# A change to a kernel

A Trainium2 kernel in raw Bass for eight cores. Each change is traced through the code before it is run; then its result is given, and at the end why.

## The inputs

From the reference program:

~~~python
D_MODEL = 1024
BATCH = 1
SEQ = 1024
DEPTH = 1
ATT_HEADS = 16
ATT_KV_HEADS = 4
ATT_HEAD_DIM = 64
ATT_WINDOW = 128
ATT_BLOCK = 128
ROPE_THETA = 10000.0
MLSTM_HEADS = 4
MLSTM_V_DIM = D_MODEL // MLSTM_HEADS
MLSTM_QK_DIM = MLSTM_V_DIM // 2
MLSTM_CHUNK = 128
MLSTM_CONV = 4
D_FF = 2816
RMS_EPS = 1e-5
ATT_Q_W = ATT_HEADS * ATT_HEAD_DIM
ATT_KV_W = ATT_KV_HEADS * ATT_HEAD_DIM
ML_QK_W = MLSTM_HEADS * MLSTM_QK_DIM
ML_V_W = MLSTM_HEADS * MLSTM_V_DIM
SPLITS = (ATT_Q_W, ATT_KV_W, ATT_KV_W, ML_QK_W, ML_QK_W, ML_V_W, ML_V_W,
          MLSTM_HEADS, MLSTM_HEADS, D_MODEL, D_MODEL)
IN_PROJ_W = sum(SPLITS)
kernel_name = "hybrid_swa_sink_mlstm_macaron"
_drawn_inputs = setup_inputs
def setup_inputs(seed: int = 0) -> dict:
    key = jax.random.key(seed)
    ks = jax.random.split(key, 24)
    f32 = jnp.float32
    def nrm(k, shape, scale):
        return jax.random.normal(k, shape, f32) * scale
    def gain(k, shape):
        return 1.0 + 0.02 * jax.random.normal(k, shape, f32)
    L = DEPTH
    return {
        "x": jax.random.normal(ks[0], (BATCH, SEQ, D_MODEL), f32),
        "ffn1_norm": gain(ks[1], (L, D_MODEL)),
        "ffn1_w_gate": nrm(ks[2], (L, D_MODEL, D_FF), D_MODEL ** -0.5),
        "ffn1_w_up": nrm(ks[3], (L, D_MODEL, D_FF), D_MODEL ** -0.5),
        "ffn1_w_down": nrm(ks[4], (L, D_FF, D_MODEL), D_FF ** -0.5),
        "mix_norm": gain(ks[5], (L, D_MODEL)),
        "w_in": nrm(ks[6], (L, D_MODEL, IN_PROJ_W), D_MODEL ** -0.5),
        "b_i": nrm(ks[7], (L, MLSTM_HEADS), 0.1),
        "b_f": jnp.linspace(3.0, 6.0, MLSTM_HEADS, dtype=f32)[None, :] + nrm(ks[8], (L, MLSTM_HEADS), 0.1),
        "attn_sinks": nrm(ks[9], (L, ATT_HEADS), 1.0),
        "conv_w": nrm(ks[10], (L, MLSTM_CONV, 2 * ML_QK_W), MLSTM_CONV ** -0.5),
        "conv_b": nrm(ks[11], (L, 2 * ML_QK_W), 0.01),
        "head_norm": gain(ks[12], (L, ML_V_W)),
        "w_att": nrm(ks[13], (L, ATT_Q_W, D_MODEL), ATT_Q_W ** -0.5),
        "w_mlstm": nrm(ks[14], (L, ML_V_W, D_MODEL), ML_V_W ** -0.5),
        "w_out": nrm(ks[15], (L, D_MODEL, D_MODEL), D_MODEL ** -0.5),
        "ffn2_norm": gain(ks[16], (L, D_MODEL)),
        "ffn2_w_gate": nrm(ks[17], (L, D_MODEL, D_FF), D_MODEL ** -0.5),
        "ffn2_w_up": nrm(ks[18], (L, D_MODEL, D_FF), D_MODEL ** -0.5),
        "ffn2_w_down": nrm(ks[19], (L, D_FF, D_MODEL), D_FF ** -0.5),
        "final_norm": gain(ks[20], (D_MODEL,)),
    }
def setup_inputs(seed=0):
    import zlib
    import numpy as np
    out = dict(_drawn_inputs(seed))
    spreads = {}
    factors = {'ffn1_norm': 5.741,
     'mix_norm': 5.124,
     'b_i': 64.0,
     'attn_sinks': 64.0,
     'conv_b': 64.0,
     'head_norm': 176.139,
     'ffn2_norm': 27.091,
     'final_norm': 25.673}
    for name, (base, spread) in spreads.items():
        noise = np.random.default_rng([zlib.crc32(name.encode()), seed]).standard_normal(out[name].shape)
        drawn = base * np.exp(spread * noise) if base else spread * noise
        out[name] = __import__('jax').numpy.asarray(drawn.astype(out[name].dtype))
    for name, factor in factors.items():
        out[name] = (out[name] * factor).astype(out[name].dtype)
    return out
~~~

## The kernel

This version passes the check below. Parts that the changes do not touch are left out, as marked.

~~~python
from contextlib import ExitStack
import numpy as np
import concourse.bass as bass
from concourse import mybir
from concourse.alu_op_type import AluOpType as ALU
ACT = mybir.ActivationFunctionType
F32 = mybir.dt.float32
F32R = mybir.dt.float32r
CORES = 8
P = 128
D = 1024
S = 1024
KT = D // P
HALF = 512
F = 2816
FT = F // P
PAIRS = FT // 2
# ... lines 18 to 25 left out
OWN = slice(S - P, S)
# ... lines 27 to 34 left out
KH = KT // 2
# ... lines 36 to 44 left out
UNIT_OF = {pj: n for n, pj in enumerate(SEQ)}
BLOCK_OF = {"11": 1, "12": 2, "21": 3, "22": 4, "11 again": 1, "12 again": 2, 1: 1, 2: 2, 4: 4, 5: 5, 6: 1, 7: 3, 3: 2}
WARM = 7
DOWN_ORDER = (4, 5, 7, 6, 1, 3, 2)
# ... lines 49 to 56 left out
ALL_TOKENS, EARLY, LATE = slice(0, S), slice(0, HALF), slice(HALF, S)
# ... lines 58 to 60 left out
U_GATES = FFN_UNITS
U_KM = U_GATES + 1
U_QM = U_KM + 1
U_MIX = U_QM + MH
U_KV = U_MIX + MH - 1 + KT
U_O = U_KV + KT // 2
U_GA = U_O + KT
U_V = U_GA + KT
U_ATT = U_V + KT
U_GM = U_ATT + KT
U_ML = U_GM + KT
# ... lines 72 to 77 stand in the diff
RAW, MID_RAW, KEYS_RAW, LATE_RAW, STATE_RAW, LAST_RAW = 4, 2, 1, 4, 2, 4
KEYS_SLOT = RAW + MID_RAW
LATE_SLOT = KEYS_SLOT + KEYS_RAW
STATE_SLOT = LATE_SLOT + LATE_RAW
LAST_SLOT = STATE_SLOT + STATE_RAW
MERGE_SLOT = LAST_SLOT + LAST_RAW
HEADS_SLOT = MERGE_SLOT + 1
GAIN_SLOT = HEADS_SLOT + 2
DECAY_SLOT = GAIN_SLOT + 1
HEAD_GAIN_SLOT = DECAY_SLOT + 1
RAW_SLOTS = HEAD_GAIN_SLOT + 1
SLOTS, MID_SLOTS, LATE_SLOTS = 3, 2, 4
AHEAD = 5
# ... lines 91 to 113 left out
def slots_of_units(*groups, last=None):
    slots, last = {}, dict(last or {})
    for n in range(FFN_UNITS, N_UNITS):
# ... lines 117 to 164 left out
def hybrid_chunk(nc, up_stream, down_stream, w_stream, x_rows, x_t, cols, ident_d, sinks, rope_d, mask_d, mask_big, chunk_mask,
                 head_gain, final_gain, hidden_d, out):
    with ExitStack() as ctx:
# ... lines 168 to 207 left out
        w_hi = [at_w(f"w_hi{i}", [P, D], F32R) for i in range(SLOTS)]
        w_lo = [at_w(f"w_lo{i}", [P, D], F32R) for i in range(SLOTS)]
# ... lines 210 to 229 left out
        small = {n: keep(n, [P, MH]) for n in ("dn", "rn", "hss", "hroot", "hr", "hs", "scl")}
        one = {n: keep(n, [P, 1]) for n in ("ss2", "ss3", "turn2", "root2", "r2", "s2", "rstd2", "turn")}
# ... lines 232 to 266 left out
        def tiles_at(name, *offsets):
            return [region(at, keep_base)(f"{name}{i}", [P, D]) for i, at in enumerate(offsets)]
# ... lines 269 to 274 left out
        hid_raw = [t for i, at in enumerate((h_base + 6 * tile_bytes, h_base + 7 * tile_bytes, m_base + tile_bytes, m_base))
                   for take in [region(at, keep_base)] for t in [take(f"hid_raw{2 * i + h}", [P, HALF]) for h in range(2)]]
        hid_in = [region(at, keep_base)(f"hid_in{i}", [P, 2, HALF], F32R)
                  for i, at in enumerate((m_base + 2 * tile_bytes, extra_base, extra_base + tile_bytes, c_base))]
# ... lines 279 to 295 left out
        w_hi += [at_h(f"w_hi_mid{i}", [P, D], F32R) for i in range(MID_SLOTS)]
        w_lo += [at_h(f"w_lo_mid{i}", [P, D], F32R) for i in range(MID_SLOTS)]
# ... lines 298 to 349 left out
        x2 = at_ra("x2", [P, D])
        o_t = at_ra("o_t", [P, D])
# ... lines 352 to 354 left out
        f_hi = at_x("f_hi", [P, FT, P], F32R)
        f_lo = at_x("f_lo", [P, FT, P], F32R)
        sil = [at_x(f"sil{i}", [P, HALF]) for i in range(2)]
        hid = [at_x(f"hid{i}", [P, HALF]) for i in range(2)]
        at_h = region(h_base, m_base)
        w_hi += [at_h(f"w_hi_late{i}", [P, D], F32R) for i in range(LATE_SLOTS)]
        w_lo += [at_h(f"w_lo_late{i}", [P, D], F32R) for i in range(LATE_SLOTS)]
        at_m = region(m_base, w_base)
        w_raw += [at_m(f"w_raw_late{i}", [P, D]) for i in range(LATE_RAW)]
        for i, tile in enumerate((lo_tile + 2, lo_tile + 3, hi_tile + 4, hi_tile + 5, lo_tile + 4, lo_tile + 5)):
            w_raw.append(over_window(tile)(f"w_raw_last{i}", [P, D]))
        for i, tile in enumerate((lo_tile + 0, hi_tile + 6, hi_tile + 7, lo_tile + 6, lo_tile + 7, lo_tile + 1)):
            w_raw.append(over_window(tile)(f"w_raw_read{i}", [P, D]))
        ps = [e(nc.psum_tensor(f"ps{i}", [P, S], F32)) for i in range(4)]
# ... lines 369 to 379 left out
        (s_whi, s_wlo, s_unit) = [sem(n) for n in ("s_whi", "s_wlo", "s_unit")]
# ... lines 381 to 383 left out
        b = {n: sem("b_" + n) for n in (
# ... lines 385 to 393 left out
            "y_turned", "y_hi", "y_lo", "x2", "x2_squares", "token_root", "token_rstd", "x2_turned",
            "x2_hi", "x2_lo", "silu2", "hid", "hid_turned", "f_hi", "f_lo", "x3", "x3_squares", "x3_sum",
            "x3_gained", "out_a", "out_b", "stored", "dve_step")}
        split_slots = slots_of_units((SLOTS, -1, 0, N_UNITS), (MID_SLOTS, -1, U_QM, U_KV + 2),
                                     (LATE_SLOTS, -1, U_V + 3, N_UNITS),
                                     last={n % SLOTS: n for n in range(ALL_UNITS - 3, ALL_UNITS)})
        raw_slots = slots_of_units((RAW, -1, 0, N_UNITS), (MID_RAW, -1, U_QM + 2, U_KV + 2),
                                   (KEYS_RAW, -1, U_O + 4, U_OUT),
                                   (LATE_RAW, U_V + 6, U_V + 7, N_UNITS), (STATE_RAW, U_ATT + 2, U_ATT + 3, N_UNITS),
                                   (LAST_RAW, U_GA + 6, U_GA + 7, U_ATT, U_GM + 7, U_GM + 8, N_UNITS),
                                   (1, U_O + 5, U_O + 6, U_GM + 4), (2, U_V + 2, U_V + 3, U_GM),
                                   (1, U_V + 2, U_V + 3, U_D2), (1, U_ATT + 5, U_ATT + 6, N_UNITS),
                                   (1, U_ATT, U_ATT + 1, N_UNITS))
        def slot(n):
            return split_slots[n]
# ... lines 409 to 430 left out
        def done(n):
            if n < UP_UNITS:
                return s_unit, n + 1
            if n < ALL_UNITS:
                i, u = divmod(n - UP_UNITS, DOWN_GROUPS)
                return s_unit, UP_UNITS + PAIRS * i + min(2 * u + 2, PAIRS)
            return s_unit, UP_UNITS + PAIRS * len(DOWN_ORDER) + n - ALL_UNITS + 1
# ... lines 438 to 443 left out
        def load_unit(sp, n):
# ... lines 445 to 460 left out
            elif RAW <= raw(n) < KEYS_SLOT:
                sp.wait_ge(*done(ALL_UNITS - 1))
# ... lines 463 to 467 left out
            elif raw(n) >= STATE_SLOT:
                sp.wait_ge(*done(U_V + KT - 1))
            elif raw(n) >= LATE_SLOT:
                sp.wait_ge(*done(U_V + KT // 2 - 1))
            sp.dma_start(w_raw[raw(n)][:], w_stream[n - FFN_UNITS]).then_inc(s_w[raw(n)], 16)
        def split_hi(act, n):
            act.wait_ge(s_w[raw(n)], 16 * loads[n])
            if split_before[n] is not None:
                act.wait_ge(*done(split_before[n]))
            elif slot(n) < SLOTS:
                act.wait_ge(*done(ALL_UNITS - 1 - (ALL_UNITS - 1 - slot(n)) % SLOTS))
            elif SLOTS <= slot(n) < SLOTS + MID_SLOTS:
                act.wait_ge(*done(ALL_UNITS - 1))
            elif slot(n) >= SLOTS + MID_SLOTS:
                act.wait_ge(b["kh_step"], STEPS)
            nc.scalar.copy(w_hi[slot(n)][:], w_raw[raw(n)][:]).then_inc(s_whi, 1)
# ... lines 484 to 489 left out
        def split_lo(dve, n):
            dve.wait_ge(s_whi, n + 1)
            nc.vector.tensor_tensor(w_lo[slot(n)][:], w_raw[raw(n)][:], w_hi[slot(n)][:].bitcast(F32),
                                    ALU.subtract).then_inc(s_wlo, 1)
# ... lines 494 to 496 left out
        def dve_splits(dve, first, end):
            for n in range(first, end):
                split_lo(dve, n)
        def ready(pe, n):
            pe.wait_ge(s_wlo, n + 1)
        def products(pe, n, targets, ks=D_ORDER, last=True):
# ... lines 503 to 508 left out
            if last:
                mm.then_inc(s_unit, 1)
# ... lines 511 to 513 left out
        def row_products(pe, n, o, hi, lo, k, last):
# ... lines 515 to 519 left out
            mm.then_inc(s_unit, 1)
        def pair_products(pe, n, o, hi, lo, k0, last):
            for kk in range(2):
                k = k0 + kk
                for i, (a, wt) in enumerate(((hi, w_hi), (lo, w_hi), (hi, w_lo))):
                    mm = nc.tensor.matmul(o, a[:, k, :], wt[slot(n)][:, kk * HALF:(kk + 1) * HALF],
                                          start=(k == 0 and i == 0), stop=(k == last and i == 2))
            mm.then_inc(s_unit, 1)
# ... lines 528 to 531 left out
        def pe_square_sums(pe):
            pe.wait_ge(s_acc, len(NORM_STEPS))
            for j in range(KT):
                mm = nc.tensor.matmul(ps[2][:, j:j + 1], sqacc[:, j * P:(j + 1) * P], ones[:], start=True, stop=True,
                                      skip_group_check=True)
# ... lines 537 to 544 left out
        def act_norm(act, j):
# ... lines 546 to 548 left out
            nc.scalar.activation(ra_hi[:, d, t], x[:, d, t], ACT.Copy, scale=col[:, g:g + 1]).then_inc(s_ahi, 1)
            if j == 0:
                nc.scalar.activation(sqacc[:], x[:, d, :], ACT.Square).then_inc(s_acc, 1)
            else:
# ... lines 553 to 555 left out
                nc.scalar.activation(squares_at(j), x[:, d, t], ACT.Square).then_inc(s_sq, 1)
# ... lines 557 to 571 left out
        def dve_square_sum(dve, j):
# ... lines 573 to 575 left out
            nc.vector.tensor_tensor(sqacc[:, t], sqacc[:, t], squares_at(j), ALU.add).then_inc(s_acc, 1)
        def dve_rsqrt(dve, out_t, rec, sv, root_t, ss, inv_n, step, tally):
            nc.vector.reciprocal(rec, root_t).then_inc(step, 1)
            nc.vector.tensor_scalar(sv, ss, inv_n, EPS, ALU.mult, ALU.add).then_inc(step, 1)
# ... lines 580 to 584 left out
            nc.vector.tensor_scalar(sv, sv, -0.5, 1.5, ALU.mult, ALU.add).then_inc(step, 1)
            dve.wait_ge(step, tally.up())
            return nc.vector.tensor_tensor(out_t, rec, sv, ALU.mult)
        def dve_token_rsqrt(dve, norm, tally):
            step = b["dve_step"]
            rec, sv = one["r2"][:], one["s2"][:]
            nc.vector.tensor_scalar(sv, one["ss2"][:], 1.0 / D, EPS, ALU.mult, ALU.add).then_inc(step, 1)
            dve.wait_ge(b["token_root"], norm)
            nc.vector.reciprocal(rec, one["root2"][:]).then_inc(step, 1)
# ... lines 594 to 596 left out
            nc.vector.tensor_scalar(sv, sv, -0.5, 1.5, ALU.mult, ALU.add).then_inc(step, 1)
            dve.wait_ge(step, tally.up())
            nc.vector.tensor_tensor(one["rstd2"][:], rec, sv, ALU.mult).then_inc(b["token_rstd"], 1)
# ... lines 600 to 638 left out
        def window_hi(act, n):
# ... lines 640 to 654 left out
            if n >= SLOTS:
                act.wait_ge(*done(n - SLOTS))
            src, width = left_operand(n)
            nc.scalar.copy(w_hi[n % SLOTS][:, 0:width], src[:, 0:width]).then_inc(s_whi, 1)
        def window_lo(dve, n):
# ... lines 660 to 663 left out
            nc.vector.tensor_tensor(w_lo[n % SLOTS][:, 0:width], src[:, 0:width],
                                    w_hi[n % SLOTS][:, 0:width].bitcast(F32), ALU.subtract).then_inc(s_wlo, 1)
        def dve_s1(dve, p):
# ... lines 667 to 671 left out
            nc.vector.tensor_tensor(raw_tile(p, 5)[:], raw_tile(p, 3)[:], raw_tile(p, 4)[:],
                                    ALU.add).then_inc(f["w_sum"], 1)
# ... lines 674 to 693 left out
        def stored(engine, p, *products):
            for k in [store_of(p, j) for j in products]:
                engine.wait_ge(s_store[k % STORE_SLOTS], 16 * (k // STORE_SLOTS + 1))
        def act_m1_out(act, p):
            act.wait_ge(s_unit, UNIT_OF[p, 1] + 1)
# ... lines 699 to 706 left out
        def act_m6_out(act, p):
            act.wait_ge(s_unit, UNIT_OF[p, 6] + 1)
# ... lines 709 to 715 left out
        def act_m5_out(act, p):
            act.wait_ge(s_unit, UNIT_OF[p, 5] + 1)
# ... lines 718 to 722 left out
        def dve_plain(dve, p, c):
            half = int(c[1]) - 1
            dve.wait_ge(s_unit, len(PLAIN_UNITS) * p + PLAIN_DONE[c])
# ... lines 726 to 749 left out
        def dve_c11(dve, p):
            dve.wait_ge(*taken(p, "m1"))
            dve.wait_ge(s_unit, UNIT_OF[p, 2] + 1)
            nc.vector.tensor_tensor(gu11[p][:], gu11[p][:], two(ps[1]), ALU.add).then_inc(f["c"], 1)
        def dve_c22(dve, p):
            dve.wait_ge(*taken(p, "m5"))
            dve.wait_ge(s_unit, UNIT_OF[p, 7] + 1)
            nc.vector.tensor_tensor(gu22[p][:], gu22[p][:], two(chain(p)), ALU.add).then_inc(f["c"], 1)
        def dve_c12(dve, p):
            dve.wait_ge(*taken(p, "m6"))
            dve.wait_ge(s_unit, UNIT_OF[p, 3] + 1)
            nc.vector.tensor_tensor(gu12[p][:], gu12[p][:], two(ps[2]), ALU.add).then_inc(f["c"], 1)
# ... lines 762 to 770 left out
        def act_gate21(act, p):
            act.wait_ge(s_unit, UNIT_OF[p, 4] + 1)
# ... lines 773 to 845 left out
        def act_squares(act, t):
            act.wait_ge(s_x[t], 32)
            nc.scalar.activation(rows_in[t][:], rows_in[t][:], ACT.Square,
                                 accum_out=ss1[t // KH][:, t % KH:t % KH + 1]).then_inc(s_sq, 1)
# ... lines 850 to 924 left out
        def up_product(pe, n):
# ... lines 926 to 936 left out
            mm.then_inc(s_unit, 1)
        def plain_product(pe, p, at):
# ... lines 939 to 958 left out
            if last:
                mm.then_inc(s_unit, 1)
# ... lines 961 to 1168 left out
        def sp_store(sp, p, j):
            k = store_of(p, j)
            source, value = hidden_of(p, j)
# ... lines 1172 to 1174 left out
            sp.dma_start(hidden_d[j - 1, p], source).then_inc(s_store[k % STORE_SLOTS], 16)
# ... lines 1176 to 1282 left out
        def hidden_hi(act, n):
            for k in hidden_range(n):
                act.wait_ge(s_hid[k % HIDDEN_SLOTS], 16 * (k // HIDDEN_SLOTS + 3))
                if k >= SPLIT_SLOTS:
                    act.wait_ge(s_unit, UP_UNITS + k - SPLIT_SLOTS + 1)
                elif k == 0:
                    act.wait_ge(*done(UNIT_OF[PAIRS - 1, 7]))
# ... lines 1290 to 1298 left out
        def pe_down(pe):
            for n in range(UP_UNITS, ALL_UNITS):
# ... lines 1301 to 1311 left out
                for p in range(2 * u, min(2 * u + 2, PAIRS)):
# ... lines 1313 to 1315 left out
                    for m in range(KH):
                        w = slice(p % 2 * HALF + m * P, p % 2 * HALF + (m + 1) * P)
                        for a, (wt, hl) in enumerate(((w_hi, 0), (w_hi, 1), (w_lo, 0))):
                            mm = nc.tensor.matmul(down_out(i, m), wt[n % SLOTS][:, w], h[:, hl, :],
                                                  start=(p == 0 and a == 0), stop=(p == PAIRS - 1 and a == 2),
                                                  skip_group_check=True)
                    mm.then_inc(s_unit, 1)
        def both_halves(t):
            return t.rearrange("p (h t) -> p h t", h=2)
        def dve_add(dve, target, i, m, wide):
            source = down_out(i, m)
            if wide:
                source, target = source.unsqueeze(1).to_broadcast([P, 2, HALF]), both_halves(target)
            nc.vector.scalar_tensor_tensor(target, source, 0.5, target, ALU.mult, ALU.add).then_inc(s_xadd, 1)
        def dve_adds(dve, i, m):
            j = DOWN_ORDER[i]
            lo, hi = slice(0, HALF), slice(HALF, S)
            if m == 0:
                dve.wait_ge(s_unit, UP_UNITS + PAIRS * (i + 1))
# ... lines 1335 to 1406 left out
        def sp_down_raw(sp, what, u):
            tile = (raw_a, raw_b, raw_c, raw_d)[what][u]
            quarter = (3, 2, 0, 1)[what]
            if what == 0:
                sp.wait_ge(*(done(UNIT_OF[PAIRS - 1, 1]) if u < 4 else (s_wlo, UP_UNITS)))
            else:
                if what == 1:
                    sp.wait_ge(*done(UNIT_OF[PAIRS - 1, 2 if u < 4 else 3]))
                elif what == 2:
                    sp.wait_ge(*done(UP_UNITS - 1))
                else:
                    sp.wait_ge(*done(UNIT_OF[PAIRS - 1, 5]))
# ... lines 1419 to 1421 left out
        def sp_hidden(sp, k):
# ... lines 1423 to 1427 left out
            elif k < 4:
                sp.wait_ge(*done(UNIT_OF[PAIRS - 1, 6]))
            else:
                sp.wait_ge(*done(UNIT_OF[PAIRS - 1, 7]))
            stored = store_of(p, DOWN_ORDER[i])
            sp.wait_ge(s_store[stored % STORE_SLOTS], 16 * (stored // STORE_SLOTS + 1))
# ... lines 1434 to 1495 left out
        def pe_project(pe):
# ... lines 1497 to 1516 left out
            gates(D_ORDER[KH:], EARLY).then_inc(s_unit, 1)
# ... lines 1518 to 1522 left out
            keys(D_ORDER[KH + 2:], early).then_inc(s_unit, 1)
            for c in range(MH):
# ... lines 1525 to 1539 left out
                mm.then_inc(s_unit, 1)
# ... lines 1541 to 1557 left out
            for u in range(KT // 2):
# ... lines 1559 to 1568 left out
                mm.then_inc(s_unit, 1)
# ... lines 1570 to 1588 left out
        def turn_window(pe, s):
# ... lines 1590 to 1598 left out
            for i, o in enumerate(turned(s)):
                for t in range(2):
                    k, block = 2 * p + t, slice(c * P, (c + 1) * P)
                    source = ra[:, i, k, block].bitcast(F32) if p == 0 else window_sum[k][:, block]
                    mm = nc.tensor.transpose(o[:, t * P:(t + 1) * P], source, ident[:])
            mm.then_inc(b["h_cols"], 1)
        def pe_state(pe):
# ... lines 1606 to 1647 left out
            def state(k):
# ... lines 1649 to 1656 left out
                mm.then_inc(s_unit, 1)
# ... lines 1658 to 1745 left out
        def act_attention(act, at):
# ... lines 1747 to 1752 left out
            for i in range(HALF_GROUPS):
                a = i % 2
                if at == scores_at(i) + 1:
                    act.wait_ge(b["neg_max"], i + 1)
                    for bb in range(2):
                        h = 2 * i + bb
                        p = sm[a][:, bb * 2 * P:(bb + 1) * 2 * P]
                        nc.scalar.activation(p, p, ACT.Exp, bias=nm[:, h:h + 1], scale=HD ** -0.5,
                                             accum_out=rs[:, h:h + 1]).then_inc(b["exp"], 1)
# ... lines 1762 to 1773 left out
        def dve_attention(dve, at):
            step = b["dve_step"]
            for i in reversed(range(HALF_GROUPS)):
                a = i % 2
                q = slice(2 * i, 2 * i + 2)
                if at == scores_at(i):
# ... lines 1780 to 1783 left out
                    for bb in range(2):
                        h, c = 2 * i + bb, slice(bb * 2 * P, (bb + 1) * 2 * P)
                        nc.vector.tensor_tensor_reduce(sm[a][:, c], att_bank(i)[:, c], mk[:], 1.0, sink8[:, h:h + 1],
                                                       ALU.add, ALU.max, mx[:, h:h + 1]).then_inc(b["masked"], 1)
# ... lines 1788 to 1790 left out
                    nc.vector.tensor_tensor(sn[:, q], sinkc[:, q], nm[:, q], ALU.add).then_inc(b["sink_less_max"], 1)
                if at == scores_at(i) + 2:
                    dve.wait_ge(b["exp"], 3 * (i + 1))
                    nc.vector.tensor_tensor(rd[:, q], rs[:, q], es[:, q], ALU.add).then_inc(step, 1)
# ... lines 1795 to 1809 left out
        def act_project(act):
            act_splits(act, U_QM, U_QM + MH - 1)
            act_root2(act)
            act.wait_ge(*done(U_GATES))
# ... lines 1814 to 1846 left out
            nc.scalar.activation(yq[:], yq[:], ACT.Copy, scale=float(DK) ** -0.5).then_inc(b["queries"], 1)
# ... lines 1848 to 1863 left out
            act.wait_ge(*done(U_KV - 1))
# ... lines 1865 to 1881 left out
            act.wait_ge(*done(U_O - 1))
# ... lines 1883 to 1895 left out
        def act_state(act):
# ... lines 1897 to 1901 left out
            for s in range(STEPS):
# ... lines 1903 to 1925 left out
                for gate, n in ((sg_o, U_O), (sg_a, U_GA)):
                    if gate_unit(s) == n + KT - 1:
                        act.wait_ge(b["own_lo"], 1)
                        act.wait_ge(*done(n + KT - 1))
# ... lines 1930 to 1946 left out
            act.wait_ge(*done(U_V + KT - 1))
# ... lines 1948 to 1952 left out
        def conv(dve, dst, src, first, c, kind):
            t0 = C_CONV + (2 * c + kind) * 5
            dve.wait_ge(b["first_tap"], convs.n // 3 + 1)
            for t in (2, 1, 0):
                if t < 2:
                    dve.wait_ge(b["conv"], convs.n)
                nc.vector.scalar_tensor_tensor(dst, src(first + t), col[:, t0 + t:t0 + t + 1], dst, ALU.mult,
                                               ALU.add).then_inc(b["conv"], 1)
                convs.up()
        def dve_project(dve):
# ... lines 1963 to 1967 left out
            nc.vector.tensor_tensor(rz[:], ps[0][0:32 + MH, :], r_tt[:], ALU.add).then_inc(b["evacuated"], 1)
# ... lines 1969 to 1973 left out
            nc.vector.tensor_scalar(rz_f, rz_f, col[32:32 + MH, C_BF:C_BF + 1], None,
                                    ALU.add).then_inc(b["gate_biased"], 1)
            dve.wait_ge(s_const2, 16 * N_CONST2)
            nc.vector.scalar_tensor_tensor(chunk(rz_i), chunk(rz_i), col[0:MH, C_BI:C_BI + 1],
                                           cmask[:, 1, :].unsqueeze(2).to_broadcast([MH, NB, P]), ALU.add,
                                           ALU.add).then_inc(step, 1)
# ... lines 1980 to 1984 left out
            def keys_out(c):
                dve.wait_ge(*done(km_unit(c)))
# ... lines 1987 to 1993 left out
            def queries_out(c):
                dve.wait_ge(*done(U_QM + c))
                nc.vector.tensor_copy(zqm[:, c, :], qm_out(c)[:, 1]).then_inc(step, 1)
                dve.wait_ge(step, steps.up())
                nc.vector.tensor_tensor(zqm[:, c, :], qm_out(c)[:, 0], zqm[:, c, :], ALU.add).then_inc(step, 1)
# ... lines 1999 to 2002 left out
            split_lo(dve, km_unit(1))
# ... lines 2004 to 2006 left out
            dve_splits(dve, q_unit(0), q_unit(1) + 1)
            queries_out(2)
            queries_out(3)
            split_lo(dve, km_unit(2))
# ... lines 2011 to 2016 left out
            nc.vector.tensor_tensor_scan(r_b[:], r_d[:], r_f[:], 0.0, ALU.mult, ALU.add).then_inc(step, 1)
# ... lines 2018 to 2024 left out
            nc.vector.tensor_tensor_scan(m_rows[:], r_shift[:], rows[0:MH, :], 0.0, ALU.add,
                                         ALU.max).then_inc(b["rows"], 1)
            keys_out(1)
            dve_splits(dve, q_unit(2), km_unit(3) + 1)
            keys_conv(1)
            dve.wait_ge(b["rows"], 1)
            nc.vector.tensor_tensor(r_mp[:], m_rows[:, S - P - 1:S - P], r_ends[:, PRE - 1:PRE],
                                    ALU.add).then_inc(step, 1)
            nc.vector.tensor_copy(r_e[:, PRE - 1:PRE], r_ends[:, PRE - 1:PRE]).then_inc(step, 1)
            dve.wait_ge(step, steps.up(2))
            for c in reversed(range(PRE - 1)):
                nc.vector.tensor_tensor(r_e[:, c:c + 1], r_e[:, c + 1:c + 2], r_ends[:, c:c + 1],
                                        ALU.add).then_inc(step, 1)
# ... lines 2038 to 2040 left out
            nc.vector.tensor_tensor(chunk(rows[32:32 + MH, :])[:, 0:PRE, :], chunk(rows[0:MH, :])[:, 0:PRE, :],
                                    r_e[:].unsqueeze(2).to_broadcast([MH, PRE, P]), ALU.add).then_inc(step, 1)
# ... lines 2043 to 2046 left out
            nc.vector.tensor_tensor(rows[96:96 + MH, OWN], m_rows[:, OWN], r_b[:, OWN], ALU.add).then_inc(b["rows"], 1)
            nc.vector.tensor_scalar(sink8[:], sinkc[:], HD ** 0.5, None, ALU.mult).then_inc(step, 1)
            steps.up()
            dve_splits(dve, q_unit(4), q_unit(5) + 1)
            keys_out(2)
            dve_splits(dve, q_unit(6), q_unit(7) + 1)
            keys_conv(2)
            keys_out(3)
            dve_splits(dve, U_KV, U_KV + 2)
# ... lines 2056 to 2059 left out
            dve_splits(dve, U_KV + 2, U_KV + 4)
            for c in range(4):
                dve_weigh(dve, c)
                if c == 1:
                    split_lo(dve, U_O)
# ... lines 2065 to 2084 left out
        def pool_rows(pool):
            chunk = lambda t: t.rearrange("h (c l) -> h c l", l=P)
            pool.wait_ge(*done(ALL_UNITS - 1))
# ... lines 2088 to 2094 left out
        def pool_keys(pool):
            for c in range(PRE):
                pool.wait_ge(b["keys_weighed"], c + 1)
                pool.wait_ge(b["key_sum"], c + 1)
                nc.gpsimd.tensor_tensor(ksum[:], ksum[:], kwf[c % 2][:], ALU.add).then_inc(b["key_sum"], 1)
        def dve_rope_q(dve, half):
# ... lines 2101 to 2116 left out
            nc.vector.tensor_tensor(zh, zh, th, ALU.add).then_inc(b["q_rope"], 1)
        def dve_rope_k(dve, t):
# ... lines 2119 to 2134 left out
            nc.vector.tensor_tensor(kdup[:, t], zk3.unsqueeze(2).to_broadcast([P, KV_HEADS, 2, HD]),
                                    kt.rearrange("p j a d -> p j (a d)").unsqueeze(2)
                                    .to_broadcast([P, KV_HEADS, 2, HD]), ALU.add).then_inc(b["k_rope"], 1)
# ... lines 2138 to 2147 left out
        def dve_add_parts(dve, k):
            dve.wait_ge(b["own_hi"], 1)
            dve.wait_ge(*done(U_O - 1))
            t = slice(0, S - P)
            nc.vector.tensor_tensor(window_sum[k][:, t], ra_hi[:, k, t].bitcast(F32),
                                    ra_lo[:, k, t].bitcast(F32), ALU.add).then_inc(s_added, 1)
        def dve_state(dve):
# ... lines 2155 to 2159 left out
            for s in range(STEPS):
# ... lines 2161 to 2170 left out
                if gate_split(LO_STEPS, s) is not None and s % 3 == 0:
                    split_lo(dve, gate_split(LO_STEPS, s))
# ... lines 2173 to 2179 left out
                if gate_split(LO_STEPS, s) is not None and s % 3 != 0:
                    split_lo(dve, gate_split(LO_STEPS, s))
                if s % PRE == PRE - 1:
                    take_sums(s // PRE)
                if s in V_SPLITS:
                    split_lo(dve, U_V + V_SPLITS.index(s))
            for k in range(KT):
                dve_attention(dve, STEPS + k)
                dve_splits(dve, *value_splits(k))
                if k == 1:
                    dve.wait_ge(b["spread"], 1)
                    nc.vector.tensor_tensor(dmt[:].rearrange("p (h l) -> p h l", h=MH),
                                            ps[1][:, HALF:].rearrange("p (h l) -> p h l", h=MH),
                                            mbig[:].unsqueeze(1).to_broadcast([P, MH, P]),
                                            ALU.add).then_inc(b["decay_masked"], 1)
# ... lines 2195 to 2205 left out
        def pe_own(pe):
# ... lines 2207 to 2232 left out
            def pairs(unit, o, hi, lo, half, us):
                for u in range(*us):
                    n = unit(half, u)
                    ready(pe, n)
                    pair_products(pe, n, o[:, half * HALF:(half + 1) * HALF], hi, lo, 2 * u, KT - 1)
# ... lines 2238 to 2242 left out
            def turn_x2(half):
                pe.wait_ge(b["x2"], half + 1)
                pe.wait_ge(*((b["x2_lo"], 4) if half else (b["y_lo"], 2)))
                for t in range(4 * half, 4 * half + 4):
                    mm = nc.tensor.transpose(x2_turned(t), x2[:, t * P:(t + 1) * P], ident[:])
# ... lines 2248 to 2263 left out
            def turn_hidden(blk):
                pe.wait_ge(b["hid"], blk + 1)
                if blk >= 2:
                    pe.wait_ge(b["f_lo"], blk - 1)
# ... lines 2268 to 2290 left out
            for u in range(KT // 2):
                n = f2_unit(F2_BLOCKS, u)
                ready(pe, n)
                for kk in range(2):
                    k = 2 * u + kk
                    for i, (a, wt) in enumerate(((x2_hi, w_hi), (x2_lo, w_hi), (x2_hi, w_lo))):
                        for t in range(2):
                            w0 = (2 * kk + t) * F2_REST
                            mm = nc.tensor.matmul(o[:, t * HALF:t * HALF + F2_REST], a[:, k, :],
                                                  wt[slot(n)][:, w0:w0 + F2_REST],
                                                  start=(k == 0 and i == 0), stop=(k == KT - 1 and i == 2))
                mm.then_inc(s_unit, 1)
            turn_hidden(F2_BLOCKS - 1)
            for half in range(2):
                for u in range(FT // 2):
                    if half == 0 and u == 2:
                        turn_hidden(F2_BLOCKS)
                    if half == 0 and u % 2 == 0:
# ... lines 2309 to 2315 stand in the diff
            nc.scalar.copy(nd[:].rearrange("p h v -> p (h v)"), ps[1][:]).then_inc(b["nd"], 1)
            act_splits(act, U_GM + 1, U_GM + 2)
            act.wait_ge(b["rn"], 1)
            act.wait_ge(b["nd"], 1)
            for h in range(MH):
                nc.scalar.activation(hm[:, h, :], nd[:, h, :], ACT.Square, scale=small["rn"][:, h:h + 1],
                                     accum_out=small["hss"][:, h:h + 1]).then_inc(b["squares"], 1)
            split_hi(act, U_GM + 2)
            act.wait_ge(b["squares"], MH)
            nc.scalar.activation(small["hroot"][:], small["hss"][:], ACT.Sqrt, bias=col[:, C_EPS:C_EPS + 1],
                                 scale=1.0 / DV).then_inc(b["h_root"], 1)
# ... lines 2327 to 2330 left out
            act.wait_ge(*done(U_GM + KT - 1))
# ... lines 2332 to 2336 left out
            def take_x2(half):
                act.wait_ge(b["x2_turned"], half + 1)
                for t in range(4 * half, 4 * half + 4):
                    g = C_GAIN + 2 * KT + t
                    nc.scalar.activation(x2_hi[:, t, :], x2_turned(t), ACT.Copy,
# ... lines 2342 to 2350 left out
            act.wait_ge(b["x2"], 2)
            nc.scalar.activation(ym[:], x2[:], ACT.Square, accum_out=one["ss2"][:]).then_inc(b["x2_squares"], 1)
            act_splits(act, U_F2 + 7, U_F2 + 9)
            act.wait_ge(b["x2_squares"], 1)
            nc.scalar.activation(one["root2"][:], one["ss2"][:], ACT.Sqrt, bias=col[:, C_EPS:C_EPS + 1],
                                 scale=1.0 / D).then_inc(b["token_root"], 1)
            nxt = U_F2 + 9
            for blk in range(F2_BLOCKS + 1):
                width = HALF if blk < F2_BLOCKS else F2_REST
                last = f2_last(blk)
                act_splits(act, nxt, last + AHEAD)
                nxt = last + AHEAD
                if blk >= 2:
                    act.wait_ge(b["hid"], blk - 1)
                act.wait_ge(*done(last))
                act.wait_ge(b["token_rstd"], 1)
                nc.scalar.activation(sil[blk % 2][:, 0:width], ps[2 + blk % 2][:, 0:width], ACT.Silu,
                                     scale=one["rstd2"][:]).then_inc(b["silu2"], 1)
                if blk >= 1:
                    act_hidden(act, blk - 1)
            act_splits(act, nxt, U_D2 + AHEAD)
# ... lines 2372 to 2389 stand in the diff
            return o, slice(4 * blk, 4 * blk + tiles)
        def act_hidden(act, blk):
            o, f = hidden_tiles(blk)
            act.wait_ge(b["hid_turned"], blk + 1)
            nc.scalar.copy(f_hi[:, f, :].rearrange("p t q -> p (t q)"), o).then_inc(b["f_hi"], 1)
        def dve_hidden_lo(dve, blk):
            o, f = hidden_tiles(blk)
            dve.wait_ge(b["f_hi"], blk + 1)
            nc.vector.tensor_tensor(f_lo[:, f, :].rearrange("p t q -> p (t q)"), o,
                                    f_hi[:, f, :].rearrange("p t q -> p (t q)").bitcast(F32),
                                    ALU.subtract).then_inc(b["f_lo"], 1)
        def dve_own(dve):
            step = b["dve_step"]
            dve_splits(dve, U_ATT + 6, U_GM + 1)
            dve.wait_ge(b["den"], 1)
            den = ps[0][:, 0:MH]
            nc.vector.tensor_tensor(small["dn"][:], den, cb[:, PRE, 3, :], ALU.max).then_inc(step, 1)
            dve.wait_ge(step, steps.up())
            nc.vector.scalar_tensor_tensor(small["dn"][:], den, -1.0, small["dn"][:], ALU.mult,
                                           ALU.max).then_inc(step, 1)
            dve.wait_ge(step, steps.up())
            nc.vector.reciprocal(small["rn"][:], small["dn"][:]).then_inc(b["rn"], 1)
            dve_splits(dve, U_GM + 1, U_GM + 3)
            dve.wait_ge(b["h_root"], 1)
            dve_rsqrt(dve, small["scl"][:], small["hr"][:], small["hs"][:], small["hroot"][:], small["hss"][:],
                      1.0 / DV, step, steps).then_inc(step, 1)
            dve.wait_ge(step, steps.up())
            nc.vector.tensor_tensor(small["scl"][:], small["scl"][:], small["rn"][:],
                                    ALU.mult).then_inc(b["h_scale"], 1)
            dve_splits(dve, U_GM + 3, U_GM + 6)
            dve.wait_ge(*done(U_ATT + KT - 1))
# ... lines 2421 to 2423 left out
            dve_splits(dve, U_GM + 6, U_ML + 1)
# ... lines 2425 to 2428 left out
            def merge(half):
                c = slice(half * HALF, (half + 1) * HALF)
                dve.wait_ge(*done(ml_unit(half, 3)))
# ... lines 2432 to 2435 left out
                nc.vector.tensor_tensor(y[:, c], y[:, c], ym[:, c], ALU.add).then_inc(b["y"], 1)
            def merge_lo(half):
                dve.wait_ge(b["y_hi"], half + 1)
                t = slice(4 * half, 4 * half + 4)
# ... lines 2440 to 2443 left out
            def residual(half):
                c = slice(half * HALF, (half + 1) * HALF)
                dve.wait_ge(*done(out_unit(half, 3)))
                nc.vector.tensor_tensor(x2[:, c], ps[0][:, c], x1t[:, c], ALU.add).then_inc(b["x2"], 1)
# ... lines 2448 to 2454 left out
            dve_splits(dve, U_ML + 1, U_OUT - 1)
            merge(0)
            dve_splits(dve, U_OUT - 1, U_OUT + 1)
            merge_lo(0)
            dve_splits(dve, U_OUT + 1, U_OUT + 3)
            merge(1)
            dve_splits(dve, U_OUT + 3, U_OUT + 5)
            merge_lo(1)
            dve_splits(dve, U_OUT + 5, U_F2)
            residual(0)
            split_lo(dve, U_F2)
            x2_low(0)
            residual(1)
            dve_splits(dve, U_F2 + 1, U_F2 + 5)
            x2_low(1)
            dve_splits(dve, U_F2 + 5, U_F2 + 9)
# ... lines 2471 to 2474 left out
            for blk in range(F2_BLOCKS + 1):
                width = HALF if blk < F2_BLOCKS else F2_REST
                last = f2_last(blk)
                dve_splits(dve, nxt, last + AHEAD)
                nxt = last + AHEAD
                if blk >= 2:
                    dve.wait_ge(b["hid_turned"], blk - 1)
                dve.wait_ge(b["silu2"], blk + 1)
                nc.vector.scalar_tensor_tensor(hid[blk % 2][:, 0:width], ps[2 + blk % 2][:, HALF:HALF + width],
                                               one["rstd2"][:], sil[blk % 2][:, 0:width], ALU.mult,
                                               ALU.mult).then_inc(b["hid"], 1)
                if blk >= 1:
# ... lines 2487 to 2515 stand in the diff
            pool.wait_ge(s_hgain, 16)
            nc.gpsimd.tensor_tensor(sg_o[:], sg_o[:], hgain[:], ALU.mult).then_inc(b["gated_gain"], 1)
            pool.wait_ge(b["h_scale"], 1)
            pool.wait_ge(b["squares"], MH)
            pool.wait_ge(b["gated_gain"], 1)
            nc.gpsimd.tensor_tensor(hm[:], nd[:], small["scl"][:].unsqueeze(2).to_broadcast([P, MH, DV]),
                                    ALU.mult).then_inc(b["h"], 1)
            pool.wait_ge(b["h"], 1)
            hh = hm[:].rearrange("p h v -> p (h v)")
            nc.gpsimd.tensor_tensor(hh, hh, sg_o[:], ALU.mult).then_inc(b["h_gated"], 1)
        block = e(nc.Block())
        @block.sync
        def _(sp):
            sp_up(sp)
            sp_down(sp)
            for n in range(U_GATES, U_F2):
                if n == U_V:
                    sp.wait_ge(b["kh_step"], PRE)
                    sp.wait_ge(b["own_lo"], 1)
                    sp.dma_start(hgain[:], head_gain).then_inc(s_hgain, 16)
                load_unit(sp, n)
            for n in range(U_F2, N_UNITS):
                if n == U_D2 + FT // 2:
# ... lines 2539 to 2548 stand in the diff
            pe.wait_ge(s_ones, 1)
            pe_up(pe)
            pe_down(pe)
            pe_project(pe)
            pe_state(pe)
            pe_own(pe)
        @block.scalar
        def _(act):
            act_up(act)
            act_down(act)
# ... lines 2559 to 2581 left out
    both = np.stack([g, u])
# ... lines 2583 to 2599 left out
def ffn_chunk_stream(gate, up, down):
    blocks = []
    for blk in range(F2_BLOCKS):
        c = slice(blk * HALF, (blk + 1) * HALF)
        blocks.append(row_tiles(np.concatenate([gate[:, c], up[:, c]], axis=1)))
    blocks[0:2] = [blk[r:r + 4] for r in (0, 4) for blk in blocks[0:2]]
    c = slice(F2_BLOCKS * HALF, F)
# ... lines 2607 to 2634 left out
    before = np.where(m > l, 0.0, -BIG)
# ... lines 2636 to 2638 left out
    for core in range(CORES):
# ... lines 2640 to 2660 left out
~~~

## The check

Each version is built for the chip and then run in the instruction-level simulator with its race detector on. The run must end, and the outputs must be finite and agree with the reference within bounds. A version can fail by a data race, a semaphore race, a deadlock, NaN or inf, wrong values, a read of memory that it has not written, or a refusal by the build. The simulator fills memory that was never written with NaN and refuses most reads of bytes that still belong to an earlier tile.

## Change 1, to the kernel above

~~~diff
--- before.py
+++ after.py
@@ -72,6 +72,10 @@
 U_OUT = U_ML + KT
 U_F2 = U_OUT + KT
 F2_BLOCKS = F // HALF
+LAST_PARTS = (slice(0, HALF), slice(HALF, HALF + HALF // 2), slice(HALF + HALF // 2, D))
+QUARTER_WIDTH = HALF // 2
+ACT_OUT = slice(0, 3 * P)
+DVE_OUT = slice(3 * P, D)
 F2_REST = F - F2_BLOCKS * HALF
 U_D2 = U_F2 + KT * F2_BLOCKS + KT // 2
 N_UNITS = U_D2 + FT
@@ -2309,7 +2313,19 @@
                         pe.wait_ge(b["f_lo"], u // 2 + 1)
                     n = U_D2 + FT // 2 * half + u
                     ready(pe, n)
-                    pair_products(pe, n, ps[0][:, half * HALF:(half + 1) * HALF], f_hi, f_lo, 2 * u, FT - 1)
+                    if n < N_UNITS - 1:
+                        pair_products(pe, n, ps[0][:, half * HALF:(half + 1) * HALF], f_hi, f_lo, 2 * u,
+                                      FT - 1 - 2 * half)
+            for q in range(2):
+                for kk in range(2):
+                    k, w = FT - 2 + kk, kk * HALF + q * QUARTER_WIDTH
+                    for i, (a, wt) in enumerate(((f_hi, w_hi), (f_lo, w_hi), (f_hi, w_lo))):
+                        mm = nc.tensor.matmul(last_out(q), a[:, k, :], wt[slot(N_UNITS - 1)][:, w:w + QUARTER_WIDTH],
+                                              start=(kk == 0 and i == 0), stop=(kk == 1 and i == 2))
+                mm.then_inc(s_unit, 1)
+        last_sums = one["ss3"][:], small["hss"][:, 0:1], one["ss2"][:]
+        def last_out(q):
+            return ps[2][:, q * HALF:q * HALF + QUARTER_WIDTH]
         def act_own(act):
             act_splits(act, U_ATT + 6, U_GM + 1)
             act.wait_ge(b["num"], 1)
@@ -2372,18 +2388,21 @@
             act_hidden(act, F2_BLOCKS)
             act_splits(act, U_D2 + AHEAD, N_UNITS)
             nc.scalar.activation(one["turn2"][:], ones[:], ACT.Sqrt)
-            for half in range(2):
-                c = slice(half * HALF, (half + 1) * HALF)
-                act.wait_ge(b["x3"], half + 1)
-                nc.scalar.activation(sil[half][:], x2[:, c], ACT.Square,
-                                     accum_out=one["ss2" if half else "ss3"][:]).then_inc(b["x3_squares"], 1)
+            for i, c in enumerate(LAST_PARTS):
+                act.wait_ge(b["x3"], (1, 3, 4)[i])
+                if i == 2:
+                    act.wait_ge(b["x3_squares"], 1)
+                nc.scalar.activation(sil[i % 2][:, 0:c.stop - c.start], x2[:, c], ACT.Square,
+                                     accum_out=last_sums[i]).then_inc(b["x3_squares"], 1)
             act.wait_ge(b["x3_sum"], 1)
             nc.scalar.activation(one["root2"][:], one["ss2"][:], ACT.Sqrt, bias=col[:, C_EPS:C_EPS + 1],
                                  scale=1.0 / D).then_inc(b["token_root"], 1)
             act.wait_ge(b["x3_gained"], 1)
             act.wait_ge(b["token_rstd"], 2)
-            nc.scalar.activation(o_t[:, 0:HALF], o_t[:, 0:HALF], ACT.Copy,
+            nc.scalar.activation(o_t[:, ACT_OUT], o_t[:, ACT_OUT], ACT.Copy,
                                  scale=one["rstd2"][:]).then_inc(b["out_a"], 1)
+            act.wait_ge(b["out_a"], 1)
+            act.dma_start(out[:, ACT_OUT], o_t[:, ACT_OUT]).then_inc(b["stored"], 16)
         def hidden_tiles(blk):
             tiles = 4 if blk < F2_BLOCKS else F2_REST // P
             o = ps[1][:, (blk % 2) * HALF:(blk % 2) * HALF + tiles * P]
@@ -2487,29 +2506,36 @@
                     dve_hidden_lo(dve, blk - 1)
             dve_splits(dve, nxt, U_D2 + AHEAD)
             dve_hidden_lo(dve, F2_BLOCKS)
-            dve_splits(dve, U_D2 + AHEAD, N_UNITS - 1)
-            def last_residual(half):
-                c = slice(half * HALF, (half + 1) * HALF)
-                dve.wait_ge(*done(U_D2 + FT // 2 * (half + 1) - 1))
-                nc.vector.scalar_tensor_tensor(x2[:, c], ps[0][:, c], 0.5, x2[:, c], ALU.mult,
-                                               ALU.add).then_inc(b["x3"], 1)
-            def last_gained(half):
-                c = slice(half * HALF, (half + 1) * HALF)
-                dve.wait_ge(b["x3"], half + 1)
+            dve_splits(dve, U_D2 + AHEAD, N_UNITS)
+            def last_residual(i):
+                if i < 2:
+                    c, source = slice(i * HALF, (i + 1) * HALF), ps[0][:, i * HALF:(i + 1) * HALF]
+                    dve.wait_ge(*done(U_D2 + FT // 2 * (i + 1) - 1 - i))
+                else:
+                    c, source = LAST_PARTS[i - 1], last_out(i - 2)
+                    dve.wait_ge(s_unit, done(N_UNITS - 1)[1] + i - 2)
+                    dve.wait_ge(b["x3"], 2)
+                nc.vector.scalar_tensor_tensor(x2[:, c], source, 0.5, x2[:, c], ALU.mult, ALU.add).then_inc(b["x3"], 1)
+            def last_gained(i):
+                c = LAST_PARTS[i]
+                dve.wait_ge(b["x3"], (1, 3, 4)[i])
                 dve.wait_ge(s_gain, 16)
                 nc.vector.tensor_tensor(o_t[:, c], x2[:, c], gain[:, c], ALU.mult).then_inc(b["x3_gained"], 1)
             last_residual(0)
-            split_lo(dve, N_UNITS - 1)
             last_gained(0)
-            last_residual(1)
-            last_gained(1)
-            dve.wait_ge(b["x3_squares"], 2)
-            nc.vector.tensor_tensor(one["ss2"][:], one["ss2"][:], one["ss3"][:], ALU.add).then_inc(b["x3_sum"], 1)
+            for i in range(1, len(LAST_PARTS)):
+                if i == 1:
+                    last_residual(1)
+                last_residual(i + 1)
+                last_gained(i)
+            dve.wait_ge(b["x3_squares"], 3)
+            nc.vector.scalar_tensor_tensor(one["ss2"][:], last_sums[0], last_sums[1], last_sums[2], ALU.add,
+                                           ALU.add).then_inc(b["x3_sum"], 1)
             dve.wait_ge(b["x3_sum"], 1)
             dve_token_rsqrt(dve, 2, steps)
             dve.wait_ge(b["token_rstd"], 2)
-            dve.wait_ge(b["x3_gained"], 2)
-            nc.vector.tensor_scalar(o_t[:, HALF:], o_t[:, HALF:], one["rstd2"][:], None,
+            dve.wait_ge(b["x3_gained"], 3)
+            nc.vector.tensor_scalar(o_t[:, DVE_OUT], o_t[:, DVE_OUT], one["rstd2"][:], None,
                                     ALU.mult).then_inc(b["out_b"], 1)
         def pool_own(pool):
             pool.wait_ge(b["gate_sigmoids"], 1)
@@ -2539,10 +2565,8 @@
                     sp.wait_ge(s_wlo, last_raw[GAIN_SLOT] + 1)
                     sp.dma_start(gain[:], final_gain).then_inc(s_gain, 16)
                 load_unit(sp, n)
-            for half in range(2):
-                c = slice(half * HALF, (half + 1) * HALF)
-                sp.wait_ge(b["out_b" if half else "out_a"], 1)
-                sp.dma_start(out[:, c], o_t[:, c]).then_inc(b["stored"], 16)
+            sp.wait_ge(b["out_b"], 1)
+            sp.dma_start(out[:, DVE_OUT], o_t[:, DVE_OUT]).then_inc(b["stored"], 16)
             sp.wait_ge(b["stored"], 32)
         @block.tensor
         def _(pe):
~~~

### Trace

1. The diff, hunk by hunk.
- Constants: `LAST_PARTS` = 0:512, 512:768, 768:1024; `QUARTER_WIDTH` = 256; `ACT_OUT` = 0:384; `DVE_OUT` = 384:1024.
- `pe_own`: the last unit leaves `ps[0]` and goes to `ps[2]` in two quarters, each incrementing `s_unit`. `last_sums` and `last_out` are new.
- `act_own`: three squares instead of two, over `sil`, `ss3`, `hss[:, 0:1]` and `ss2`; a 384-wide scale; a store issued from the Activation queue.
- `dve_own`: all splits before `last_residual(0)`; four residuals, three gained products, a three-way sum, a 640-wide scale.
- SP: one store of 640 columns, then the wait for `stored` 32.

2. Unit numbers. F = 2816 gives FT = 22, F2_BLOCKS = 5 and F2_REST = 256. U_D2 = U_F2 + 44 and N_UNITS = U_D2 + 22. Half 0 runs U_D2..U_D2+10 and half 1 runs U_D2+11..U_D2+21. The guard `if n < N_UNITS - 1` skips only half 1, u = 10.

3. Does each accumulation cover its terms and close? In half 0 the last k is 21 and u = 10 gives k = 20, 21, so it stops at 21. In half 1 `FT - 1 - 2 * half` is 19; u = 0 starts at k = 0, u = 5 takes 10 and 11, u = 9 takes 18 and 19 and stops. The new loop takes k = 20 and 21, with six matmuls per quarter, start on the first and stop on the sixth. The weight column is `kk * HALF + q * QUARTER_WIDTH`: 0, 512 for q = 0 and 256, 768 for q = 1. That matches the `kk * HALF` layout in `pair_products`, so q = 0 is output 512:768 and q = 1 is 768:1024. All 22 terms are present once.

4. Are the operands of the new matmuls ready? `ready(pe, n)` still runs for n = N_UNITS-1, since it stands before the guard. `f_lo` is awaited to 10 // 2 + 1 = 6 in half 0, which is block 5, holding k = 20, 21. `f_hi` of block 5 precedes it through `dve.wait_ge(b["f_hi"], blk + 1)`.

5. Is `ps[2]` free? Block 4 uses `ps[2 + 4 % 2]` = `ps[2]` in both banks; block 5 uses `ps[3]`. The Silu read of `ps[2]` precedes `silu2` = 5, which the Vector product awaits before it reads the upper bank and increments `hid` to 5. PE passes `turn_hidden(4)`, with `pe.wait_ge(b["hid"], blk + 1)`, long before. The hidden transposes go to `ps[1]`. Nothing printed reads `ps[2]` after that, so its last readers are ordered ahead of the new writes.

6. Is there a bank clash between PE and Vector? `last_out(0)` starts at column 0 of `ps[2]` and `last_out(1)` at column 512. A bank holds 512 fp32, so they are two banks. While PE writes q = 1, Vector can read q = 0 or `ps[0]`'s second bank: other banks. The Trainium skill's page on PSUM gives a collision only for the same bank and quadrant, and the `first_mm` of q = 1 clears only its own bank.

7. Values of `s_unit`. Let V be `done(N_UNITS - 1)[1]`. The units before leave V-1; q = 0 makes V, q = 1 makes V+1. `last_residual(0)` waits for done(U_D2+10). `last_residual(1)` waits for done(U_D2 + 22 - 1 - 1) = done(U_D2+20) = V-1, when half 1 has its k = 19. `last_residual(2)` waits for V and `last_residual(3)` for V+1. Matmuls complete in program order, so each value has one meaning.

8. Residual order on Vector: 0, gained 0, 1, 2, gained 1, 3, gained 2. `x3` goes 1, 2, 3, 4 in that order. Residual 2 rewrites x2[512:768], which residual 1 wrote: the same-engine hazard needs a semaphore, and `dve.wait_ge(b["x3"], 2)` supplies it. Residual 3 rewrites 768:1024 under the same wait. Gained 1 waits for 3, gained 2 for 4, gained 0 for 1. Each column of 512:1024 gets 0.5 × (k 0..19) and then 0.5 × (k 20, 21), with x2 added once. The product is right.

9. Scalar side. i = 0 awaits x3 1 and reads 0:512; i = 1 awaits 3 and reads 512:768, which no later residual writes; i = 2 awaits 4. Could residual 3 hit what i = 1 reads? It writes 768:1024 only. `sil[0]` is written by i = 0 and again by i = 2, and `act.wait_ge(b["x3_squares"], 1)` orders them. `sil[1]` was last read by the block 5 product, before `x3` rose.

10. Is `hss[:, 0:1]` safe as a third accumulator? It is a `keep` tile [P, MH], fp32. Its old readers are the head-norm Sqrt, which precedes `h_root`, and `dve_rsqrt`, whose steps are awaited before `h_scale`. Pool reads `scl`, not `hss`. The accumulator output must overwrite, not add to the old value: `ss2` took the x2 squares and then the x3 squares with no clear between them in the passing version, so a stale sum would have shown there. The question closes by that count.

11. The sum: `scalar_tensor_tensor(ss2, ss3, hss, ss2, add, add)` gives ss3 + hss + ss2, after `x3_squares` 3. All three are written by then. Both tensor inputs and the pointer scalar lie in SBUF at partition 0, so the quadrant rule is kept. `x3_sum` 1 gates the Sqrt and the rsqrt chain. No step increment was added or removed, so the tally `steps` still counts true.

12. Can moving the last split ahead of `last_residual(0)` deadlock? `split_lo(N_UNITS-1)` needs `s_whi`, raised by Scalar in `act_splits(act, U_D2 + AHEAD, N_UNITS)`, which waits for loads and earlier PE units only. PE in these units waits for `s_wlo`, `f_lo` and `hid`, all from earlier Vector instructions, and never for `x3`. SP's loads wait for splits. No cycle appears. The exact `split_before` entry is in lines left out, but it names an earlier unit, and no such unit needs a residual.

13. Output. Scalar scales o_t[0:384] after `x3_gained` 1 (columns 0:512) and `token_rstd` 2. Vector scales 384:1024 after `x3_gained` 3. Columns 384:512 were not touched by Scalar, so each column is scaled once. The Activation DMA follows `act.wait_ge(b["out_a"], 1)`, since a DMA does not otherwise wait for its own engine's write. SP awaits `out_b`.

14. Can the shared semaphore `stored` be met by mixed increments? The only printed wait is for 32, the whole total of two DMAs of 16. The skill's DMA page warns about two DMAs on one semaphore only for partial counts. The two destinations 0:384 and 384:1024 are disjoint and cover D. A plain DMA from Activation is legal.

15. Names: `last_out` and `last_sums` stand at the level of `hybrid_chunk` and are bound before the block functions run; `ss3`, `hss` and `ones` exist. No new memory is allocated.

16. Weighing. No fault was found. The riskiest new access is the PE write to `ps[2]` after block 4's readers; `pe.wait_ge(b["hid"], blk + 1)` with blk = 4 closes it. Next is the second update of x2[512:1024], closed by `dve.wait_ge(b["x3"], 2)`. The forecast is that the version passes; the remaining doubt lies in lines left out.

Verdict before the run: it passes the check (chance of passing: 91 in 100).

### Result

The version passed the check. It also gave the right result on a Trainium2 chip.

## Why change 1 passed

A near version failed with a data race:

~~~text
PsumBankConflict: PSUM bank conflict (core 0): DVE READ(ps0) and the earlier PE WRITE(ps0) both use PSUM bank 1, partitions 0-31, and nothing orders them: the earlier instruction is PE instruction #4533 and engine DVE is only synchronized with PE instructions through #4527.
Prior Instruction I-6574 :  PE Matmult out=[dt.float32@ps0_set+768:[[1024, 128], [1, 256]]] in=[dt.float32r@w_lo2_63_set+768:[[1024, 128], [1, 256]], dt.float32r@f_hi_262_set+2688:[[2816, 128], [1, 128]]] start_tensor_calc=False stop_tensor_calc=True tile_size=(128, 128) tile_position=(0, 0)  update:S[s_unit]++1
[cut]
~~~

From that version to this one:

~~~diff
--- before.py
+++ after.py
@@ -74,4 +74,5 @@
 F2_BLOCKS = F // HALF
 LAST_PARTS = (slice(0, HALF), slice(HALF, HALF + HALF // 2), slice(HALF + HALF // 2, D))
+QUARTER_WIDTH = HALF // 2
 ACT_OUT = slice(0, 3 * P)
 DVE_OUT = slice(3 * P, D)
@@ -2316,13 +2317,14 @@
                         pair_products(pe, n, ps[0][:, half * HALF:(half + 1) * HALF], f_hi, f_lo, 2 * u,
                                       FT - 1 - 2 * half)
-            for part in LAST_PARTS[1:]:
+            for q in range(2):
                 for kk in range(2):
-                    k = FT - 2 + kk
-                    w = slice(kk * HALF + part.start - HALF, kk * HALF + part.stop - HALF)
+                    k, w = FT - 2 + kk, kk * HALF + q * QUARTER_WIDTH
                     for i, (a, wt) in enumerate(((f_hi, w_hi), (f_lo, w_hi), (f_hi, w_lo))):
-                        mm = nc.tensor.matmul(ps[0][:, part], a[:, k, :], wt[slot(N_UNITS - 1)][:, w], start=False,
-                                              stop=(kk == 1 and i == 2), skip_group_check=True)
+                        mm = nc.tensor.matmul(last_out(q), a[:, k, :], wt[slot(N_UNITS - 1)][:, w:w + QUARTER_WIDTH],
+                                              start=(kk == 0 and i == 0), stop=(kk == 1 and i == 2))
                 mm.then_inc(s_unit, 1)
         last_sums = one["ss3"][:], small["hss"][:, 0:1], one["ss2"][:]
+        def last_out(q):
+            return ps[2][:, q * HALF:q * HALF + QUARTER_WIDTH]
         def act_own(act):
             act_splits(act, U_ATT + 6, U_GM + 1)
@@ -2388,5 +2390,5 @@
             nc.scalar.activation(one["turn2"][:], ones[:], ACT.Sqrt)
             for i, c in enumerate(LAST_PARTS):
-                act.wait_ge(b["x3"], i + 1)
+                act.wait_ge(b["x3"], (1, 3, 4)[i])
                 if i == 2:
                     act.wait_ge(b["x3_squares"], 1)
@@ -2507,18 +2509,23 @@
             dve_splits(dve, U_D2 + AHEAD, N_UNITS)
             def last_residual(i):
-                c = LAST_PARTS[i]
-                if i == 0:
-                    dve.wait_ge(*done(U_D2 + FT // 2 - 1))
+                if i < 2:
+                    c, source = slice(i * HALF, (i + 1) * HALF), ps[0][:, i * HALF:(i + 1) * HALF]
+                    dve.wait_ge(*done(U_D2 + FT // 2 * (i + 1) - 1 - i))
                 else:
-                    dve.wait_ge(s_unit, done(N_UNITS - 1)[1] + i - 1)
-                nc.vector.scalar_tensor_tensor(x2[:, c], ps[0][:, c], 0.5, x2[:, c], ALU.mult,
-                                               ALU.add).then_inc(b["x3"], 1)
+                    c, source = LAST_PARTS[i - 1], last_out(i - 2)
+                    dve.wait_ge(s_unit, done(N_UNITS - 1)[1] + i - 2)
+                    dve.wait_ge(b["x3"], 2)
+                nc.vector.scalar_tensor_tensor(x2[:, c], source, 0.5, x2[:, c], ALU.mult, ALU.add).then_inc(b["x3"], 1)
             def last_gained(i):
                 c = LAST_PARTS[i]
-                dve.wait_ge(b["x3"], i + 1)
+                dve.wait_ge(b["x3"], (1, 3, 4)[i])
                 dve.wait_ge(s_gain, 16)
                 nc.vector.tensor_tensor(o_t[:, c], x2[:, c], gain[:, c], ALU.mult).then_inc(b["x3_gained"], 1)
-            for i in range(len(LAST_PARTS)):
-                last_residual(i)
+            last_residual(0)
+            last_gained(0)
+            for i in range(1, len(LAST_PARTS)):
+                if i == 1:
+                    last_residual(1)
+                last_residual(i + 1)
                 last_gained(i)
             dve.wait_ge(b["x3_squares"], 3)
~~~

The easiest place to break was the split of the last unit in two, so that Vector can start on one part while PE still computes the other. The near version put both parts in `ps[0]` columns 512:768 and 768:1024, which is one bank: by the PSUM page a bank holds 512 fp32. Its `last_residual(1)` waited for `s_unit` at `done(N_UNITS - 1)[1] + i - 1`, the end of the first part only. The message names a PE write at `ps0_set+768`, 256 wide, and Vector synchronized through #4527 of #4533: the gap of six is the second part's six matmuls. The message gives no read columns, but of the reads of that bank only the one in `last_residual(1)`, of columns 512:768, has a wait that ends there: `last_residual(2)` waits for the end of the second part.

The passing version ends half 1 in `ps[0]` at k = 19 (`FT - 1 - 2 * half`). It sends k = 20 and 21 to `ps[2][:, q * HALF:q * HALF + QUARTER_WIDTH]`, so the quarters start at columns 0 and 512, in two banks. Vector reads `ps[0]` or quarter 0 while PE writes another bank. `dve.wait_ge(b["x3"], 2)` orders the second update of x2. The deciding rule, stated by the PSUM page and applied by the message, is that two engines on one bank and quadrant need an order even on disjoint columns.

The trace in hindsight. The forecast was right. Step 6 decided it: separate banks for the two quarters, with step 5 freeing `ps[2]` through `hid` at 5 and step 7 fixing the `s_unit` values. Step 12 rests partly on left-out lines (`split_before`, parts of `pe_own`); the pass settles that no deadlock occurs in the simulator. Step 10 infers from the reuse of `ss2` that the accumulator output overwrites; the simulator pass and the separate correct chip run agree with it. Step 14 rests on the printed wait for `stored` and on the DMA page.

To carry over. When a final accumulation is split so that Vector can drain one part while PE computes the next, check that the parts lie in different PSUM banks, since disjoint columns of one bank still conflict.
